# A change to a kernel

A Trainium2 kernel in Tile. Each change is traced through the code before it is run; then its result is given, and at the end why.

## The inputs

From the reference program:

~~~python
D_MODEL = 1024
BATCH = 1
SEQ = 512
DEPTH = 1
GRID_W = 64
HEAD_DIM = 64
N_Q_HEADS = 8
N_KV_HEADS = 2
GQA_GROUP = N_Q_HEADS // N_KV_HEADS
ATTN_W = N_Q_HEADS * HEAD_DIM
KV_W = N_KV_HEADS * HEAD_DIM
Q_BLOCK = 128
ROPE_THETA = 10000.0
SSD_HEAD_DIM = 64
SSD_HEADS = 8
SSD_W = SSD_HEADS * SSD_HEAD_DIM
SSD_GROUPS = 2
HEADS_PER_GROUP = SSD_HEADS // SSD_GROUPS
D_STATE = 64
D_CONV = 7
CONV_CH = SSD_W + 2 * SSD_GROUPS * D_STATE
CHUNK = 128
SPLIT_SIZES = (ATTN_W, KV_W, KV_W, SSD_W, CONV_CH, 2 * SSD_HEADS, 2 * D_MODEL)
IN_PROJ = sum(SPLIT_SIZES)
N_EXPERT_GROUPS = 4
EXPERTS_PER_GROUP = 4
N_EXPERTS = N_EXPERT_GROUPS * EXPERTS_PER_GROUP
TOP_K_IN_GROUP = 2
D_EXPERT = 512
EPS = 1e-6
kernel_name = "hybrid_gqa_ssd_hiermoe_block"
_drawn_inputs = setup_inputs
def setup_inputs(seed: int = 0) -> dict:
    key = jax.random.key(seed)
    ks = jax.random.split(key, 24)
    f32 = jnp.float32
    L = DEPTH
    def nrm(k, shape, fan_in):
        return jax.random.normal(k, shape, f32) * (fan_in ** -0.5)
    def gain(k, shape):
        return 1.0 + 0.02 * jax.random.normal(k, shape, f32)
    dt0 = jnp.exp(jax.random.uniform(ks[9], (L, 2, SSD_HEADS), f32, math.log(1e-3), math.log(1e-1)))
    dt_bias = dt0 + jnp.log(-jnp.expm1(-dt0))
    return {
        "x": jax.random.normal(ks[0], (BATCH, SEQ, D_MODEL), f32),
        "norm_mix_w": gain(ks[1], (L, D_MODEL)),
        "w_in": nrm(ks[2], (L, D_MODEL, IN_PROJ), D_MODEL),
        "b_gate": 0.02 * jax.random.normal(ks[3], (L, 2 * D_MODEL), f32),
        "q_norm_w": gain(ks[4], (L, HEAD_DIM)),
        "k_norm_w": gain(ks[5], (L, HEAD_DIM)),
        "w_attn_o": nrm(ks[6], (L, ATTN_W, D_MODEL), ATTN_W),
        "conv_w": nrm(ks[7], (L, D_CONV, CONV_CH), D_CONV),
        "conv_b": 0.02 * jax.random.normal(ks[8], (L, CONV_CH), f32),
        "dt_bias": dt_bias,
        "a_log": jnp.log(jax.random.uniform(ks[10], (L, 2, SSD_HEADS), f32, 1.0, 16.0)),
        "d_skip": 1.0 + 0.1 * jax.random.normal(ks[11], (L, SSD_HEADS), f32),
        "ssd_norm_w": gain(ks[12], (L, SSD_W)),
        "w_ssd_o": nrm(ks[13], (L, SSD_W, D_MODEL), SSD_W),
        "w_out": nrm(ks[14], (L, D_MODEL, D_MODEL), D_MODEL),
        "norm_ffn_w": gain(ks[15], (L, D_MODEL)),
        "w_router_group": nrm(ks[16], (L, D_MODEL, N_EXPERT_GROUPS), D_MODEL),
        "b_router_group": 0.01 * jax.random.normal(ks[17], (L, N_EXPERT_GROUPS), f32),
        "w_router_expert": nrm(ks[18], (L, D_MODEL, N_EXPERTS), D_MODEL),
        "b_router_expert": 0.01 * jax.random.normal(ks[19], (L, N_EXPERTS), f32),
        "w1": nrm(ks[20], (L, N_EXPERTS, D_MODEL, D_EXPERT), D_MODEL),
        "w3": nrm(ks[21], (L, N_EXPERTS, D_MODEL, D_EXPERT), D_MODEL),
        "w2": nrm(ks[22], (L, N_EXPERTS, D_EXPERT, D_MODEL), D_EXPERT),
    }
def setup_inputs(seed=0):
    import zlib
    import numpy as np
    out = dict(_drawn_inputs(seed))
    spreads = {}
    factors = {'b_gate': 4.849,
     'q_norm_w': 8.0,
     'k_norm_w': 8.0,
     'norm_ffn_w': 2.86,
     'b_router_group': 4.088,
     'b_router_expert': 8.0}
    for name, (base, spread) in spreads.items():
        noise = np.random.default_rng([zlib.crc32(name.encode()), seed]).standard_normal(out[name].shape)
        drawn = base * np.exp(spread * noise) if base else spread * noise
        out[name] = __import__('jax').numpy.asarray(drawn.astype(out[name].dtype))
    for name, factor in factors.items():
        out[name] = (out[name] * factor).astype(out[name].dtype)
    return out
~~~

## The kernel

This version passes the check below. Parts that the changes do not touch are left out, as marked.

~~~python
import math
from collections import deque
from contextlib import ExitStack
import numpy as np
import concourse.bass as bass
import concourse.tile as tile
from concourse import mybir
from concourse._compat import with_exitstack
F32 = mybir.dt.float32
F32R = mybir.dt.float32r
BF16 = mybir.dt.bfloat16
I32 = mybir.dt.int32
AF = mybir.ActivationFunctionType
ALU = mybir.AluOpType
AX = mybir.AxisListType
PSUM = bass.MemoryType.PSUM
P = 128
S = 512
D = 1024
NT = S // P
KD = D // P
NH = 8
HD = 64
# ... lines 24 to 26 left out
C_ID, C_IO, C_TOK, C_TC = 0, 128, 256, 260
C_TF, C_TB, C_TS = 268, 396, 524
# ... lines 29 to 46 left out
DLAT = 1.0
URGENT = -2000
SAME = {"dve": 0.13, "act": 0.06, "pool": 0.06}
PSB = {"mm": 2, "sc": 3, "tp": 2, "ac": 1}
CAP = 96
RN = 32
NR = CAP // RN
NQ = 4
# ... lines 55 to 60 stand in the diff
TABLE = 1.28
PL = -1486
PWO = -1166
PWE = 4323
# ... lines 65 to 69 left out
PGP = 1500
# ... lines 71 to 73 left out
def constants():
# ... lines 75 to 77 left out
    c[:, C_TF:C_TF + P] = p[:, None] <= p[None, :]
    c[:, C_TB:C_TB + P] = p[:, None] >= p[None, :]
    c[:, C_TS:C_TS + P] = p[:, None] < p[None, :]
    c[:, C_IO:C_IO + P] = p[None, :]
# ... lines 82 to 88 stand in the diff
    ang_r = (tok // 64).astype(np.float32)[:, None] * inv[None, :]
    ang_c = (tok % 64).astype(np.float32)[:, None] * inv[None, :]
    cos = np.concatenate([np.cos(ang_r)] * 2 + [np.cos(ang_c)] * 2, axis=1)
    sin = np.concatenate([-np.sin(ang_r), np.sin(ang_r), -np.sin(ang_c), np.sin(ang_c)], axis=1)
# ... lines 93 to 95 left out
class Late:
    def __init__(self, make, *a, **kw):
        self.make, self.tile = lambda: make(*a, **kw), None
# ... lines 99 to 102 left out
class Plan:
    def __init__(self, engines, pools):
        self.free, self.todo, self.tag, self.busy, self.table = dict(engines), [], None, {}, None
        self.pools = {k: [0.0] * n for k, n in pools.items()}
    def job(self, engine, us, emit, after=(), take=(), free=(), prio=0, lat=None, tab=None, duty=1.0):
        j = [engine, us, emit, list(after), list(take), list(free), prio, len(self.todo), None,
             LAT if lat is None else lat, self.tag, tab, duty]
        self.todo.append(j)
        return j
    def chain(self, engine, steps, after=(), take=(), free=(), prio=0):
        for i, (us, f, *e) in enumerate(steps):
            after = [self.job(e[0] if e else engine, us, f, after, take if i == 0 else (),
                              free if i == len(steps) - 1 else (), prio, tab=e[1] if len(e) > 1 else None)]
        return after[0]
    def release(self, j, names):
        j[5] += names
    def give(self, names, after):
        return self.job("any", 0.0, lambda: None, after, free=names, lat=0.0)
# ... lines 121 to 179 left out
def tile_block(ctx: ExitStack, tc: tile.TileContext, x, norm_mix_w, w_in, b_gate, q_norm_w, k_norm_w,
# ... lines 181 to 184 left out
    V, A, T, G = nc.vector, nc.scalar, nc.tensor, nc.gpsimd
    x, out = x[0], out[0]
    ctx.enter_context(tc.manual_schedule(engines={nc.sync.engine}))
    cp = ctx.enter_context(tc.tile_pool(name="cp", bufs=1))
    tiny = ctx.enter_context(tc.tile_pool(name="tiny", bufs=2))
    rawp = ctx.enter_context(tc.tile_pool(name="rawp", bufs=NB_RAW))
    whl = ctx.enter_context(tc.tile_pool(name="whl", bufs=NB_WHL))
    psp = ctx.enter_context(tc.tile_pool(name="psp", bufs=2, space=PSUM))
    h2_d = tc.dram_tile([S, D], F32, name="h2_d")
# ... lines 194 to 197 left out
    def pool(name, side=None):
        st = ExitStack()
        p = st.enter_context(tc.tile_pool(name=name, bufs=1, side=side, reuse_waits="tile"))
        return p, st
    def alloc(pl_, tag, kb, bufs):
        def f(nm, dt=F32, pat=None, **kw):
# ... lines 204 to 207 left out
    def rsqrt(y, v, n, eps=EPS):
        st = [(0.2, lambda: G.tensor_scalar(v, v, eps, None, op0=ALU.add), "pool")] if eps else []
        return st + [(0.3 + 0.165 * n, lambda: G.tensor_tensor(y, v, mhalf[:, 0:n], op=ALU.pow), "pool")]
    whl2, lp, wcount = [], [], [0]
# ... lines 212 to 226 left out
    ap1 = ctx.enter_context(tc.tile_pool(name="ap1", bufs=1, reuse_waits="tile"))
    a8 = alloc(ap1, "a8", 8, 4)
    qp, qp_x = pool("qp")
    a4 = alloc(qp, "a4", 4, NA4)
    def a2(nm, dt=F32, pat=None, **kw):
# ... lines 232 to 236 left out
    job = plan.job
# ... lines 238 to 240 left out
        if nm not in t_:
# ... lines 242 to 252 left out
    cst = cp.tile([P, C_TF], F32, name="cst")
# ... lines 254 to 293 left out
        j_ = job("pool", 1.03, lambda a=a, b=b, src=src: prm_load(a, b, src), prio=-800)
# ... lines 295 to 324 left out
    for i, nm in enumerate(LOADS.split()):
        kind, n = nm[0], int(nm[1:])
# ... lines 327 to 333 left out
        j_ = job("pe", 0.107, lambda: warm(1), [j_fv] + [j_] * (n > 0), ["ac"] * (n == 0), ["ac"] * (n == WARM - 1), prio=-50)
# ... lines 335 to 348 left out
        G.tensor_tensor(xts[t], xts[t], nmw, op=ALU.mult)
# ... lines 350 to 362 left out
    j_ = None
    for t in range(NT):
        o = PN[t]
        j_ = job("act", 1.04, lambda t=t: n_sq(t), [ld["x%d" % t]], prio=o)
        if t in POOLX:
            k_ = job("pool", 2.3, lambda t=t: n_w(t), [j_, ld["c3"]], prio=o + 1)
        j_ = plan.chain("dve", n_rs(t), [j_], prio=o)
# ... lines 370 to 385 left out
    def kv_lo(i):
        V.tensor_tensor(t_["kv", i][1], t_["kvr", i], t_["kv", i][0].bitcast(F32), op=ALU.subtract)
    def q_whi(i):
        w_ = [tl("qw%s%d" % (x_, i // 2), g8, F32R, K8, k=4) for x_ in "hl"]
        t_["qw", i] = [x_[:, i % 2 * 2:i % 2 * 2 + 2, :] for x_ in w_]
        A.activation(t_["qw", i][0], t_["qr", i], AF.Copy)
    def q_wlo(i):
        V.tensor_tensor(t_["qw", i][1], t_["qr", i], t_["qw", i][0].bitcast(F32), op=ALU.subtract)
# ... lines 394 to 404 left out
    def kv_lo_out(t):
        bk = t_["kvb", t]
        V.tensor_tensor(v_s[:, t, :, 64:128], bk[:, 128:256].rearrange("p (g d) -> p g d", g=2),
                        v_s[:, t, :, 0:64].bitcast(F32), op=ALU.subtract)
        V.tensor_tensor(dtr[:, t, :], bk[:, 256:272], prm[:, 0:16], op=ALU.add)
# ... lines 410 to 419 left out
        j_ = job("act", 0.77, lambda i=i: kv_hi(i), [ld["k%d" % i]], prio=PKV + i)
        j_w["k", i] = job("dve", 0.92, lambda i=i: kv_lo(i), [j_], free=["raw"], prio=PKV + i)
    for i in range(4):
        j_ = job("act", 0.95, lambda i=i: q_whi(i), [ld["q%d" % i]], prio=PQW + i)
# ... lines 424 to 427 left out
        j_ = None
# ... lines 429 to 432 left out
        k_ = job("act", 0.32, lambda t=t: kv_hi_out(t), [j_], prio=o)
        kvo = job("dve", 0.3, lambda t=t: kv_lo_out(t), [k_, j_prm[0]], free=["sc"], prio=o)
        done["dtr"] = done.get("dtr", []) + [kvo]
        j_ = None
# ... lines 437 to 447 left out
    def rope_w():
        wv_ = prm[:, 32:160].rearrange("p (j a b c) -> p j a b c", j=2, a=2, b=2)
        st = [(0.2, lambda: G.tensor_scalar(prm[:, 32:96], prm[:, 32:96], 1.0 / math.sqrt(HD), None, op0=ALU.mult))]
        st += [(0.2, lambda b=b: G.tensor_copy(wsw.rearrange("p j (a b c) -> p j a b c", a=2, b=2)[:, :, :, b, :],
                                               wv_[:, :, :, 1 - b, :])) for b in range(2)]
        for j in range(2):
            for src, b0, dst in ((prm[:, 32 + 64 * j:96 + 64 * j], 0, wc), (wsw[:, j, :], 256, ws)):
                st.append((0.65, lambda src=src, b0=b0, dst=dst, j=j: G.tensor_tensor(
                    dst[:, j], cs_t[:, b0:b0 + 256].rearrange("p (t d) -> p t d", t=NT),
                    src.unsqueeze(1).to_broadcast([P, NT, HD]), op=ALU.mult)))
        return st
# ... lines 459 to 461 left out
    def rows_t():
        t_["pst"] = bank("tp", "pst")
        T.transpose(t_["pst"][:, :P], rows, ident)
    def rows_out():
# ... lines 466 to 478 stand in the diff
    j_rope = plan.chain("pool", rope_w(), [j_prm[2], j_prm[3], ld["c0"]], prio=PR)
    j_ = job("dve", 0.3, skip_w, [ld["rows"], ld["c2"]], prio=-120)
    j_ = job("pe", 0.11, rows_t, [j_], ["tp"], prio=-120)
    j_pc = job("dve", 0.2, rows_out, [j_], free=["tp"], prio=-120)
# ... lines 483 to 488 left out
    def k_rs(t):
        return [(0.74, lambda: V.reduce_sum(ssq[:, t, :], t_["sq", t].rearrange("p (h d) -> p h d", d=HD), axis=AX.X))
# ... lines 491 to 508 left out
    def k_add(t):
        V.tensor_tensor(qkr[t], qkr[t], t_["rt", t], op=ALU.add)
# ... lines 511 to 513 left out
        j_ = job("act", 0.63, lambda t=t: k_sq(t), [raw_q[t]], ["qa"], prio=o)
        j_ = plan.chain("dve", k_rs(t), [j_], free=["qa"], prio=o)
        j_ = job("dve", 0.74, lambda t=t: k_mul(t), [j_], prio=o)
        j_ = job("dve", 0.94, lambda t=t: k_rot(t), [j_, j_rope], ["qa"], prio=o)
        j_ = job("dve", 0.8, lambda t=t: k_cos(t), [j_], prio=o)
        qk.append(job("dve", 0.74, lambda t=t: k_add(t), [j_], free=["qa"], prio=o))
    plan.give(["a2", "a2"], qk)
    xT, x_tok, St, Sa = [Late(a8, n, F32, K4, k=4) for n in ("xT", "x_tok", "St", "Sa")]
# ... lines 522 to 526 left out
    attT_h, attT_l, ssdT_h, ssdT_l = [Late(a8, n, F32R, K4, k=4) for n in ("attT_h", "attT_l", "ssdT_h", "ssdT_l")]
# ... lines 528 to 535 left out
    def weights(i):
        kind, m = chunks[i]
        def load():
            raw = t_["raw", i] = r4("wc_r%d" % i, F32, K8, k=KD)
            if kind == "m":
                nc.sync.dma_start(raw[:, 0:4, :], wo_v[:, :, m * P:(m + 1) * P])
                nc.sync.dma_start(raw[:, 4:8, :], wa_v[:, :, m * P:(m + 1) * P])
            else:
                nc.sync.dma_start(raw, w_in_v[:, :, base[kind] + m * P:base[kind] + (m + 1) * P])
# ... lines 545 to 547 left out
        def lo():
            h_, l_ = t_["w", i]
            V.tensor_tensor(l_, t_.pop(("raw", i)), h_.bitcast(F32), op=ALU.subtract)
        j_ = last["raw"] = job("dma", 1.46, load, [last["raw"]] if i else [], take=["raw"], prio=i, lat=DLAT)
        j_ = last["hi"] = job("act", 0.95, hi, [j_] + ([last["hi"]] if i else []), ["whl"], prio=PW[0] + i)
        lo_j[i] = job("dve", 1.14, lo, [j_], free=["raw"], prio=PW[1] + i)
    def stream(i):
        kind, m = chunks[i]
        for k in range(KD):
            def unit(k=k):
                if k == 0 or (kind == "m" and k == 4):
                    t_["b", i] = t_.get(("b", i), []) + [bank("mm", "b%d_%d" % (i, k))]
                wh, wl = t_["w", i]
                if kind == "m":
# ... lines 562 to 602 left out
        j_ = job("act", 1.14, head, [u, j_pc], ["a2"], ["mm"], prio=i)
        for qs in ((0, 1), (2, 4), (5, 6)):
            j_ = job("dve", 1.45, lambda qs=qs: taps(*qs), [j_], free=["a2"] if qs[1] == 6 else [], prio=i)
        j_ = done["silu"] = job("act", 0.52, silu, [j_], prio=i, tab="silu")
# ... lines 607 to 613 left out
    for i, (kind, m) in enumerate(chunks):
        weights(i)
    plan.tag = None
    def t64(nm, f=NT * 16):
# ... lines 618 to 634 left out
    def sp_log():
        u, r, s_, z_, pl = [lambda i=i: sf(i) for i in range(5)]
        st = [(0.1, lambda: V.tensor_scalar(r(), u(), 2.0, None, op0=ALU.add)),
# ... lines 638 to 664 left out
        V.tensor_tensor(wend, wend, dt, op=ALU.mult)
# ... lines 666 to 669 left out
        V.tensor_scalar(at_s, t_["pat"][:64, :P], -1.0, None, op0=ALU.mult)
    j_ = job("dve", 0.14, sp_abs, done["dtr"], ["a2"], prio=PD)
    j_ = job("act", 0.26, sp_exp, [j_, j_prm[1]], prio=PD, tab="exp")
    j_ = plan.chain("dve", sp_log(), [j_], free=["a2"], prio=PD)
    j_ = job("pe", 0.6, sp_sum, [j_, ld["c1"]], ["sc"], prio=PD)
# ... lines 675 to 677 left out
    j_ = job("pe", 0.11, sp_at, [j_an], ["sc"], prio=PD)
    j_ = job("dve", 0.2, sp_st, [j_], free=["sc"], prio=PD)
    j_ = job("pool", 1.03, lambda: G.dma_start(at_d, at_s), [j_], prio=0)
    done["at"] = job("any", 0.0, lambda: None, [j_], lat=2.3)
    def head_t(tiles, j, nm):
        pt = psp.tile([P, 512], F32R, tag="tp", name=nm, bufs=PSB["tp"])
# ... lines 684 to 687 left out
        k_ = t_["kd", t] = a2("kd%d" % t, F32R, "p (g j a d) -> p g j a d", g=2, j=2, a=2)
# ... lines 689 to 691 left out
        k_ = t_["kd", t]
# ... lines 693 to 702 left out
        j_ = job("act", 0.4, lambda t=t: key_hi(t), [qk[t]], ["a2"], prio=PK + t)
# ... lines 704 to 719 left out
    for i, (kind, m) in enumerate(chunks[:n_in]):
# ... lines 721 to 738 left out
    def state(c, g):
        st = t_["st", c, g] = bank("sc", "st%d_%d" % (c, g))
# ... lines 741 to 759 left out
        j_ = job("dve", 0.6, lambda c=c: state_in(c, 0), xd + [done["wend"]], ["a4"], prio=100 + c)
        j_ = job("dve", 0.6, lambda c=c: state_in(c, 1), [j_], prio=100 + c)
# ... lines 762 to 838 left out
            V.scalar_tensor_tensor(yT[:, m, cs], xT[:, m, cs], pc[:, m:m + 1], t_["py", c][:, m * P:(m + 1) * P],
                                   op0=ALU.mult, op1=ALU.add)
# ... lines 841 to 863 left out
        j_ = []
# ... lines 865 to 868 left out
        j_ = job("act", 0.293 * (8 - SEGV), lambda u=u_: ssd_seg(u, True), wait, ["a4"], [] if SEGV else ["ab"], prio=o)
# ... lines 870 to 872 left out
        j_ = job("act", 0.52, lambda u=u_: ssd_e2(u), [j_ld, j_se], prio=o, tab="exp")
        j_e = job("dve", 0.6, lambda u=u_: ssd_ec(u), [j_, done["cd"]], prio=o + 1)
        j_ = job("pe", 0.21, lambda u=u_: ssd_cb(u), [done["x", 5], done["x", 4], j_ab, ld["c1"]], ["sc"], prio=o)
        j_ = job("dve", 0.34, lambda u=u_: ssd_mask(u), [j_], ["cbm"], ["sc"], prio=o)
        j_ = done["mix"] = job("dve", 1.14, lambda u=u_: ssd_mix(u), [j_, j_se], free=["cbm"], prio=o)
# ... lines 878 to 880 left out
        j_ = job("pe", 1.6, lambda u=u_: ssd_out(u), [j_, j_e, j_x] + ca[0, c] + ca[1, c], ["tp"] if g == 0 else [],
                 ["eb", "a4"] + (["a2"] if g else []), prio=o)
# ... lines 883 to 906 left out
    j_ = job("act", 0.48, y_cp, yd, ["a2"], ["ac"], prio=150)
    j_ = job("pe", 0.43, y_tr, [j_], ["sc"], ["a2"], prio=150, duty=0.5)
    j_ = plan.chain("dve", y_norm(), [j_], free=["sc"], prio=150)
# ... lines 910 to 915 left out
        j_ = job("act", 0.61, lambda m=m: y_hi(m), [sd[m]], prio=PY)
# ... lines 917 to 943 left out
        nm = t_["nm", u] = tiny.tile([P, 1], F32, tag="nm", name="nm%d" % u, bufs=8)
# ... lines 945 to 996 left out
        j_ = job("pe", 0.22, lambda h=h: q_t(h), [qdj[i], qdj[i + 1]] + prev, ["tp"], ["a4", "a4"] if h % 4 == 3 else [],
                 prio=200 + 4 * h - 6)
# ... lines 999 to 1016 left out
        j_ = job("act", 0.48, lambda h=h: out_copy(h), [j_], ["a2"], prio=o)
        j_ = job("dve", 0.6, lambda h=h: out_add(h), [j_], ["a2"] if h % 2 == 0 else [], ["ac", "a2"], prio=o)
# ... lines 1019 to 1045 left out
        j_ = job("dve", 0.6, lambda m=m: m_add(m), [j_s, j_a], prio=500 + i)
        j_ = job("act", 0.52, lambda m=m: m_hi(m), [j_], prio=500 + i)
        done["m", m] = job("dve", 0.6, lambda m=m: m_lo(m), [j_], prio=500 + i)
    ebufs = deque()
# ... lines 1050 to 1062 left out
    j_ra = job("any", 0.0, room_a, [last["u"]], free=["whl"] * 2, lat=0.0)
# ... lines 1064 to 1099 left out
    j_nfc = job("dma", 0.3, lambda: nc.sync.dma_start(nfc, norm_ffn_w[0].rearrange("(p k) -> p k", k=KD)), [j_ra], prio=980,
                lat=DLAT)
# ... lines 1102 to 1112 left out
        j_ = last[take] = job("dma", 1.46, load, deps + [last[take]] if take in last else deps, [take], prio=prio, lat=DLAT)
        j_ = last["hi"] = job("act", 0.95, hi, [j_, last["hi"]], ["whl"], prio=sp)
# ... lines 1115 to 1167 left out
    def topk(t0, t1):
# ... lines 1169 to 1173 left out
        def beats(i):
            p_, b_ = pr()[:, s5], beat()[:, s5]
            pi_ = p_[:, :, i:i + 1].to_broadcast([P, n5, 3 - i])
# ... lines 1177 to 1184 left out
        st = [(0.08 + 0.02 * n, lambda: V.reduce_max(mx5()[:, s5], lv(), axis=AX.X)),
# ... lines 1186 to 1216 left out
    def oh_first(t):
        V.tensor_tensor(oh0()[:, t, :].rearrange("p (j i) -> p j i", j=4), iota[:, 0:RN].unsqueeze(1).to_broadcast([P, 4, RN]),
                        slot[:, t, :].rearrange("p (j q) -> p j q", q=NQ)[:, :, 0:1].to_broadcast([P, 4, RN]), op=ALU.is_equal)
# ... lines 1220 to 1232 left out
    def weigh():
# ... lines 1234 to 1237 left out
        def by_q(a):
            return a.rearrange("p t (j q) -> p t q j", q=NQ)
        def rcv(i):
            return rc[:, :, :, 2:18].rearrange("p t q (j i) -> p t q j i", i=4)[:, :, :, :, i]
        return [(0.14, lambda: V.tensor_tensor(cw, prv()[:, :, 4:20], mk, op=ALU.mult)),
                (0.10, lambda: V.reduce_max(gv(), prv()[:, :, 0:4], axis=AX.X)),
                (0.14, lambda: V.reduce_sum(wsum(), cw, axis=AX.X)),
# ... lines 1245 to 1248 left out
                (0.14, lambda: V.tensor_tensor(by_q(df()), by_q(cw), rcv(0), op=ALU.subtract)),
                (0.10, lambda: V.tensor_copy(rcv(1), by_q(df()))),
                (0.14, lambda: V.tensor_tensor(by_q(df()), by_q(df()), rcv(1), op=ALU.subtract)),
# ... lines 1252 to 1262 left out
    job("act", 0.09, lambda: A.activation(sqj()[:, 0:1], mhalf[:, 0:1], AF.Exp), [j_ra], prio=930, tab="exp")
    j_ = None
# ... lines 1265 to 1271 left out
    def after_add(t, nh, prio):
        j_ = job("dve", 0.6, lambda: x2_add(t, nh), j0[t] + [j_x2[t]], free=["mm" if nh or t < 2 else "sc"], prio=prio)
        s_ = job("act", 0.61, lambda: x2_sq(t, nh), [j_, j_ra], prio=prio + 1)
        k_ = job("pe", 0.43, lambda: u_t(t, nh), [j_], ["tp"], prio=prio, duty=0.5)
        k_ = job("act", 0.48, lambda: u_out(t, nh), [k_, j_ra], ["u"], ["tp"], prio=prio)
        k_ = job("pe", 0.29, lambda: logits(t, nh), [k_, j_wr] + jl[-1:] + (lgc[t - 2:t - 1] if nh and t > 1 else []), ["sc", "ac"] if not jl else [], ["u"], prio=prio)
# ... lines 1278 to 1283 left out
        w_ = job("act", 0.65, lambda: u_w(t, nh), [j_] + j_x2, prio=prio + (2 if t < NT - 1 or nh == 0 else 8))
        return j_, s_, k_, w_
    jl, js, j_lg, j_h2, j_st, lgc, lgd = [], {}, [], [], [], [], []
    for t in range(NT):
        js[t] = [after_add(t, 0, 600 + t)]
    j_top, j_slot, w1_, j_base = {}, {}, [[] for _ in range(4)], []
    for t in range(NT):
        o = PL + 10 * t
# ... lines 1292 to 1296 left out
        j_ = job("pool", 1.03, lambda t=t: x2_store(t), [js[t][1][0]], prio=o + 5)
        j_st.append(job("dma", 1.46, lambda: None, [j_], prio=-500, lat=DLAT))
        j_r = plan.chain("dve", u_rs(t), [js[t][0][1], js[t][1][1]], prio=o)
        j_lg.append(job("dve", 0.15, lambda t=t: lg_t(t), [j_r, js[t][1][2], j_wl], prio=o))
        j_ = job("pool", 1.03, lambda t=t: h2_store(t), [js[t][0][3], js[t][1][3]], prio=o + 1)
        j_h2.append(job("dma", 1.46, lambda: None, [j_], prio=-500, lat=DLAT))
        for t0, t1 in TG:
            if t1 == t + 1:
                j_ = plan.chain("dve", topk(t0, t1), j_lg[t0:t1] + [j_beat], prio=o)
                for t2 in range(t0, t1):
# ... lines 1307 to 1309 left out
                    j_slot[t2] = job("dve", 0.08, lambda t=t2: pos_b(t), [a_, k_], prio=o)
                    if t2 == NT - 2:
                        k_ = job("pe", 0.05, base_mm, [j_top[i] for i in range(NT - 1)] + [k_], prio=o + 2)
                        j_base.append(job("dve", 0.08, base_out, [k_], prio=o + 2))
    plan.give(["sc"], lgc)
    for kq in range(4):
# ... lines 1316 to 1322 stand in the diff
                               [j_, js[t][0][3], js[t][1][3]] + pgj[kb], ["sc"] if t == h == 0 else [], prio=PGP, duty=0.9)]
                pgt[t] += pgj[kb]
    j_ = plan.chain("dve", weigh(), [j_top[t] for t in range(NT)], prio=720)
    j_w5 = j_
    j_tab = job("act", 0.09, lambda: A.activation(sqj()[:, 0:1], mhalf[:, 0:1], AF.Silu), [j_top[NT - 1]], prio=0, tab="silu")
    j_ = job("pe", 0.1, counts, [j_top[t] for t in range(NT)], prio=800)
    job("dve", 0.1, lambda: V.scalar_tensor_tensor(cnt, low, -float(OFF), t_["plt"][:, 144:160], op0=ALU.add, op1=ALU.add),
        [j_, j_slot[NT - 1]], free=["ac"], prio=800)
# ... lines 1331 to 1333 left out
    ohp = [cp.tile([P, NT, P], BF16, name="oh_%d" % r) for r in range(NR)]
    TH = [Late(h8, "TH%d" % i, F32, "p (a k s) -> p a k s", a=2, k=KD) for i in range(NR)]
    GS = [Late(a8, "GS%d" % i, F32, "p (a n) -> p a n", a=2) for i in range(2)]
    YS = [Late(lambda nm, i=i: whl.tile([P, 1024], F32, tag=("hi", "lo")[i % 2], name=nm), "YS%d" % i) for i in range(4)]
    def T_(q, r):
        i = (q % 2) * NR + r
        return TH[i // 2][:, i % 2]
    GX = Late(h8, "GX", F32, "p (a n) -> p a n", a=2)
    def g_buf(r):
        return GS[0][:, r, :] if r < 2 else GX[:, 0, :]
# ... lines 1344 to 1347 left out
    def y_buf(r):
        return YS[r][:, :]
    def s_buf(r):
# ... lines 1351 to 1356 stand in the diff
        for t in YS:
            t[:, 0:512]
    def s_oh(q, r, t0=0, t1=NT):
        n = t1 - t0
        V.tensor_tensor(oh_(q, r)[:, t0:t1].rearrange("p t (j i) -> p t j i", j=4),
                        iota[:, r * RN:(r + 1) * RN].unsqueeze(1).unsqueeze(1).to_broadcast([P, n, 4, RN]),
                        slot[:, t0:t1].rearrange("p t (j q) -> p t j q", q=NQ)[:, :, :, q:q + 1].to_broadcast([P, n, 4, RN]),
                        op=ALU.is_equal)
    def s_mm(nm, q, rs, n):
        t_["pi", nm] = bank("tp", "pi" + nm)
        for r in rs:
            for t in range(NT):
                T.matmul(t_["pi", nm][:, r * NC_:r * NC_ + n], lhsT=oh_(q, r)[:, t, :], rhs=rc[:, t, q, 0:n], start=(t == 0),
                         stop=(t == NT - 1))
    def pi_(nm):
        return t_["pi", nm][:, 0:NC_ * NR].rearrange("p (r c) -> p r c", r=NR)
    def s_ix(nm, q, rs):
# ... lines 1374 to 1399 stand in the diff
        for j in range(4):
            T.transpose(pt[:, j * P:(j + 1) * P], src[:, g[3] * 4 + j, :], ident)
    def turned(g, on_v):
# ... lines 1403 to 1431 left out
    def spent(x_, q, kk):
        for j in range(4):
            t_.pop(("raw", x_, q, kk, j))
            ebufs.append(t_.pop(("buf", x_, q, kk, j), r4))
    def by_k(a):
        return a.rearrange("n (p k) -> n k p", k=4)
    def g_silu(q, r):
        A.activation(s_buf(r).rearrange("n (k p) -> n k p", k=4), by_k(t_["p", "u", q, r]), AF.Silu, scale=ri[q][:, r:r + 1])
    def g_mul(q, r):
# ... lines 1441 to 1447 stand in the diff
        nc.sync.dma_start(t_[("raw",) + key], src)
    def source(x_, e, kk):
        if x_ in "uv":
            return (w1v if x_ == "u" else w3v)[e][:, kk * 2:kk * 2 + 2, :]
        return w2v[e][:, kk:kk + 1, :].rearrange("p k (a n) -> p (k a) n", a=2)
    def more(make, nm, after):
        t = Late(make, nm, F32, "p (a n) -> p a n", a=2)
        job("any", 0.0, lambda: ebufs.extend(halves(t)), after, free=["e"] * 2, lat=0.0)
    wo_all = [j for t in range(NT) for j in j0[t]] + [j for kq in range(4) for j in w1_[kq]]
    j_rooms = job("any", 0.0, rooms, wo_all, lat=0.0)
    uts = [js[t][n][i] for t in range(NT) for n in range(2) for i in (2, 3)]
    pgs = pgj[0] + pgj[1]
    for i in range(2):
        more(g8, "EXx%d" % i, [j for t in (2 * i, 2 * i + 1) for n in range(2) for j in js[t][n]] + j_st[2 * i:2 * i + 2])
    more(a8, "EXr0", uts + [j_rooms])
    more(a8, "EXr1", uts + pgs + [j_w5, j_tab, j_rooms])
    for i in range(2):
        more(g8, "EXu%d" % i, j_h2[2 * i:2 * i + 2] + (pgt[0] + pgt[1], pgt[2])[i])
    phases = [("u", 0), ("v", 0), ("u", 1), ("w", 0), ("v", 1), ("u", 2), ("w", 1), ("v", 2), ("u", 3), ("w", 2), ("v", 3), ("w", 3)]
    at = {ph: 2000 + 100 * i for i, ph in enumerate(phases)}
    jw, jT, jti, jri, jtu, jpi, jsT, jy, jmul, jgx, jm, jg_ = {}, {}, {}, {}, {}, {}, {}, {}, {}, {}, {}, []
    for x_, q in phases:
        for kk in range(4):
            for j in range(4):
                key = (x_, q, kk, j)
# ... lines 1473 to 1480 stand in the diff
                       prio=o - 4 + (0 if r else 19)) for t0, n in ((0, NT - 1), (NT - 1, 1))] for r in rs]
        else:
            oh = [[job("dve", 0.6, lambda r=r: s_oh(q, r), [j_slot[t] for t in range(NT)] + [j_rooms] * (q % 2) + (jti.get(q - 2, [])[:1]),
                       prio=o)] for r in rs]
        if q == 0:
            k_ = job("pe", 0.4, lambda: s_mm("a", q, rs[1:], 2), oh[1] + oh[2], ["tp"], prio=o, duty=0.1)
            jx = job("dve", 0.2, lambda: s_ix("a", q, rs[1:]), [k_], free=["tp"], prio=o)
        nm = "q%d" % q
        k_ = jpi[q] = job("pe", 0.5, lambda: s_mm(nm, q, rs, NC_), sum(oh, []) + [j_w5] + ([jx] if q == 0 else []), ["tp"], prio=o + 5 * (q == 0), duty=0.1)
        j_ = k_
        if q:
            jx = j_ = job("dve", 0.2, lambda: s_ix(nm, q, rs), [k_], prio=o)
        tis = []
        def step(i):
# ... lines 1495 to 1506 stand in the diff
    def turn_jobs(prio, tags, groups):
        dep, take, free = [], list(tags), []
        for x_, q, r, kb in groups:
            if x_ == "t":
                dep.append(jgx[q, r])
                take += ["T"] * (kb == 0)
                free += ["G"] * kb
# ... lines 1514 to 1516 left out
        k_ = jtu[groups[0]] = job("pe", 0.44 * len(groups) + 0.2, lambda: [turn(g, tag) for g, tag in zip(groups, tags)], dep, take, free, prio=prio, duty=0.5)
# ... lines 1518 to 1529 left out
    for kb in range(2):
        jT[0, 0, kb] = job("act" if kb else "dve", 1.0 if kb else 0.7, lambda kb=kb: first_out(kb), pgj[kb] + [j_rooms, j_nfc],
                           ["T"] * (kb == 0), ["sc"], prio=400)
    def up_jobs(x_, q, prev, rs=tuple(range(NR))):
        o, tags = at[x_, q] + 30 * (q == 0 and rs[0] > 0), ("sc", "sc", "sc") if x_ == "v" else ("mm", "mm", "ac")
        nk = KD
        order_ = [(r, k) for k in range(nk) for r in rs]
        if (x_, q) == ("v", NQ - 1):
            order_.sort(key=lambda o_: o_ if o_[1] >= nk - 2 else (-1, o_[1]))
        for n, (r, k) in enumerate(order_):
            dep = [jw[x_, q, k // 2, j] for j in range(4)] + [jT[q, r, k // 4]] + prev
            end = (r, k % 2) == (NR - 1, 1)
# ... lines 1542 to 1547 left out
            if k == nk - 1:
                p_ = o - 1500
                if x_ == "u":
                    jmul[q, r] = job("act", 0.6, lambda r=r: g_silu(q, r), prev + [j_top[NT - 1], jri[q, 0]], ["s"], [tags[r]], prio=p_, tab="silu")
# ... lines 1552 to 1554 left out
    def y_jobs(q, r, h, k, tag, o, prev):
        end = (r, h) == (NR - 1, "1")
# ... lines 1557 to 1562 left out
        if k == 3:
# ... lines 1564 to 1566 left out
            if hi:
                k_ = job("pool", 1.03, lambda: scatter(q, r), [jy[q, r, 0], jy[q, r, 1]] + jsc[-1:], prio=o)
                jsc.append(job("dma", 1.3, lambda: None, [k_], free=["ys"], prio=-400, lat=6.0))
        return prev
    def y_ev(h, q, r, hi):
        o, i, w_ = y_buf(r)[:, hi * 512:(hi + 1) * 512], t_["p", h, q, r], ti[q][:, r:r + 1]
        if hi:
            V.tensor_scalar(o, i, w_, None, op0=ALU.mult)
        else:
            A.activation(o, i, AF.Copy, scale=w_)
    for q in range(NQ):
        sl_jobs(q)
    u_, v_ = [[at[x_, q] for q in range(NQ)] for x_ in "uv"]
    prev, jsc = [], []
# ... lines 1581 to 1587 stand in the diff
    turn_jobs(v_[0] + 34, ("tp", "tp", "mm", "mm"), tg(1, 0) + tg(1, 1))
    turn_jobs(v_[0] + 40, ("tp", "tp", "mm"), tg(1, 2) + sg_(0, 0))
    for x_, q in phases[2:]:
        if x_ == "u":
            prev = up_jobs(x_, q, prev)
            s_ = sg_(q - 1, 0, 1, 2)[q == 1:]
            if q < NQ - 1:
                turn_jobs(u_[q] + 6, ("tp", "tp", "sc", "sc", "sc")[q == 1:], s_ + tg(q + 1, 0))
                turn_jobs(u_[q] + 14, ("tp", "tp", "sc", "sc"), tg(q + 1, 1) + tg(q + 1, 2))
            else:
                turn_jobs(u_[q] + 6, ("tp", "tp", "sc"), s_)
        elif x_ == "v":
            prev = up_jobs(x_, q, prev)
            for r in range(NR) if q == NQ - 1 else ():
                turn_jobs(v_[q], ("tp",), sg_(q, r))
        else:
            ks = [(k, h, r) for k in range(4) for h in "01" for r in range(NR)]
            tags = (("sc", "mm"), ("sc", "mm"), ("sc", "ac"))
            if q == NQ - 1:
                ks.sort(key=lambda o_: o_[2])
                tags = (("mm", "mm"), ("ac", "sc"), ("sc", "sc"))
            for n, (k, h, r) in enumerate(ks):
                prev = y_jobs(q, r, h, k, tags[r][int(h)], at[x_, q] + n, prev)
    plan.run()
    order.close()
    nxi = cp.tile([P, NE + 1], I32, name="nxi")
    nxf = cp.tile([P, NE + 1], F32, name="nxf")
    V.tensor_scalar(nxf[:, 0:NE], cnt, CAP + 0.5, None, op0=ALU.is_gt)
    for th in [CAP * i + 0.5 for i in (2, 3, 4, 5)]:
        V.scalar_tensor_tensor(nxf[:, 0:NE], cnt, th, nxf[:, 0:NE], op0=ALU.is_gt, op1=ALU.add)
    V.reduce_sum(nxf[:, NE:NE + 1], nxf[:, 0:NE], axis=AX.X)
    V.tensor_copy(nxi, nxf)
    tab = cp.tile([P, NE, 2 * NT], F32, name="tab")
    V.tensor_copy(tab[:, :, 0:NT], slot.rearrange("p t e -> p e t"))
    V.tensor_copy(tab[:, :, NT:], cw.rearrange("p t e -> p e t"))
    nc.scalar.dma_start(tab_d.rearrange("e p j -> p e j"), tab)
    cur = cp.tile([P, 2 * NT], F32, name="cur")
    rcx = cp.tile([P, NT, 8], BF16, name="rcx")
# ... lines 1626 to 1632 stand in the diff
    def xround(e):
        V.tensor_scalar(cur[:, 0:NT], cur[:, 0:NT], -float(CAP), None, op0=ALU.add)
        V.tensor_tensor(ohx, iota[:, :N].unsqueeze(1).to_broadcast([P, NT, N]),
                        cur[:, 0:NT].unsqueeze(2).to_broadcast([P, NT, N]), op=ALU.is_equal)
# ... lines 1637 to 1649 stand in the diff
            pt = bank("tp", "ptx%d" % k0)
            for j in range(4):
                T.transpose(pt[:, j * P:j * P + N], src[:N, k0 + j, :], ident[:N, :N])
            return pt.rearrange(K4, k=4)[:, :, :N]
        for k0 in (0, 4):
            V.tensor_tensor(tx[:, k0:k0 + 4, :N], turn(g.rearrange("n (k p) -> n k p", k=KD), k0),
                            nfc[:, k0:k0 + 4].unsqueeze(2).to_broadcast([P, 4, N]), op=ALU.mult)
        ex = [w[bass.ds(e, 1)].rearrange("o p k f -> p (o k) f") for w in (w1v, w3v, w2v)]
# ... lines 1658 to 1661 left out
        def product(w_, lh, nk, cols, tag, nm):
            b_ = bank(tag, nm)
            for kk in range(nk // 2):
                raw = xpiece("%s_%d" % (nm, kk), w_[:, kk * 2:kk * 2 + 2, cols])
                for k in range(2):
                    T.matmul(b_[:N, :], lhsT=lh[:, kk * 2 + k, :N], rhs=raw[:, k, :], start=kk + k == 0,
                             stop=(kk + 1) * 2 == nk and k == 1)
            return b_
        sk = s_[:N].rearrange("n (k p) -> n k p", k=4)
        A.activation(sk, by_k(product(ex[0], tx, KD, slice(0, DE), "mm", "pux")[:N]), AF.Silu, scale=fxx[:N, 3:4])
        V.scalar_tensor_tensor(sk, by_k(product(ex[1], tx, KD, slice(0, DE), "mm", "pvx")[:N]), fxx[:N, 3:4], sk,
                               op0=ALU.mult, op1=ALU.mult)
        A.activation(sT[:, :, :N], turn(s_.rearrange("n (k p) -> n k p", k=4), 0), AF.Copy)
# ... lines 1675 to 1681 stand in the diff
            with tc.If(nx_e > 0):
                nc.sync.dma_start(cur, tab_d[bass.ds(e, 1)].rearrange("o p j -> p (o j)"))
                V.tensor_copy(rcx[:, :, 0:2], rc[:, :, 0, 0:2])
                V.tensor_copy(rcx[:, :, 5:8], rc[:, :, 0, 18:21])
                V.tensor_copy(rcx[:, :, 2], cur[:, NT:])
                V.tensor_tensor(dfx, cur[:, NT:], rcx[:, :, 2], op=ALU.subtract)
                V.tensor_copy(rcx[:, :, 3], dfx)
                V.tensor_tensor(dfx, dfx, rcx[:, :, 3], op=ALU.subtract)
# ... lines 1690 to 1695 left out
def kernel(**inputs):
    import concourse.bacc as bacc
    from concourse.bass_utils import run_bass_kernel_spmd
    nc = bacc.Bacc("TRN2", target_bir_lowering=False, num_devices=1)
    arrays, args = {}, []
    vals = {n: np.ascontiguousarray(inputs[n]) for n in _INS}
    vals["consts"] = constants()
# ... lines 1703 to 1710 stand in the diff
~~~

## The check

Each version is built for the chip and then run in the instruction-level simulator with its race detector on. The run must end, and the outputs must be finite and agree with the reference within bounds. A version can fail by a data race, a semaphore race, a deadlock, NaN or inf, wrong values, a read of memory that it has not written, or a refusal by the build. The simulator fills memory that was never written with NaN and refuses most reads of bytes that still belong to an earlier tile. Tile gives a tile its slot at its first write; tiles of one tag take their slots in the order in which the code first writes them, while other ready work may be reordered; a deadlock over slots is found when the kernel is built.

## Change 1, to the kernel above

~~~diff
--- before.py
+++ after.py
@@ -55,6 +55,7 @@
 NC_ = 21
 LATG = 5.0
 OFF = 2048
+NONE = 4096
 TG = ((0, 2), (2, 3), (3, 4))
 WARM = 36
 TICK = 10.24 / 3
@@ -82,7 +83,7 @@
     for t in range(NT):
         c[:, C_TOK + t] = t * P + p
         c[:, C_TC + 2 * t] = p
-        c[:, C_TC + 2 * t + 1] = t * P
+        c[:, C_TC + 2 * t + 1] = t * P - NONE
     tok = np.arange(S)
     half = HD // 2
     inv = (np.float32(10000.0) ** (-np.arange(0, half, 2, dtype=np.float32) / np.float32(half))).astype(np.float32)
@@ -466,13 +467,11 @@
         V.tensor_copy(pc, t_["pst"][:, :R_N])
     rc = cp.tile([P, NT, NQ, NC_], BF16, name="rc")
     msk = cp.tile([P, 4], F32, name="msk")
-    spare = cp.tile([P, 1], F32, name="spare")
     tsb = cp.tile([P, P], BF16, name="tsb")
     def router_c():
         V.tensor_copy(rc[:, :, :, 0:2],
                       cst[:, C_TC:C_TC + 8].rearrange("p (t j) -> p t j", j=2).unsqueeze(2).to_broadcast([P, NT, NQ, 2]))
         V.reduce_sum(msk, ident.rearrange("p (j i) -> p j i", j=4), axis=AX.X)
-        V.tensor_scalar(spare, cst[:, C_TOK:C_TOK + 1], float(S), None, op0=ALU.add)
         V.tensor_copy(tsb, tris)
         V.reduce_sum(sel, ident.rearrange("p (q c) -> p c q", q=4)[:, 0:20, :], axis=AX.X)
     aexp = qp.tile([P, 16], F32, tag="aexp", name="aexp")
@@ -1316,7 +1315,7 @@
         plan.give(["whl"], w1_[kq])
     pgj, pgt = {0: [], 1: []}, [[], [], []]
     for t in range(NT - 1):
-        j_ = job("dve", 0.17, lambda t=t: oh_first(t), [j_slot[t]], prio=PGP)
+        j_ = job("dve", 0.17, lambda t=t: oh_first(t), [j_slot[t]], prio=-1000)
         for kb in range(2):
             for h in range(2):
                 pgj[kb] = [job("pe", 0.29 + 0.22 * (t == h == 0), lambda t=t, kb=kb, h=h: pg_first(t, kb, (2 * h, 2 * h + 1)),
@@ -1351,6 +1350,8 @@
         return (YS[3][:, 0:512], YS[3][:, 512:1024], GS[1][:, 0, 0:512])[r]
     def sT_(r):
         return (GS[1][:, 0, 512:1024], GS[1][:, 1, 0:512], GS[1][:, 1, 512:1024])[r].rearrange(K4, k=4)
+    def clear(r):
+        G.memset(g_buf(r), 0.0)
     def rooms():
         for t in TH + GS + [GX]:
             t[:, 0]
@@ -1374,26 +1375,22 @@
         if q not in ix:
             ix[q] = tiny.tile([P, NR], I32, tag="ix", name="ix%d" % q, bufs=NQ)
         a, b = rs[0], rs[-1] + 1
-        V.tensor_scalar(ix[q][:, a:b], pi_(nm)[:, a:b, 0], 0.0, None, op0=ALU.add)
+        V.tensor_scalar(ix[q][:, a:b], pi_(nm)[:, a:b, 0], float(NONE), None, op0=ALU.add)
         V.tensor_tensor(ix[q][:, a:b], ix[q][:, a:b], pi_(nm)[:, a:b, 1], op=ALU.add)
-    ix, ti, sx, ri = {}, {}, {}, {}
+    ix, ti, ri = {}, {}, {}
     def s_ti(nm, q):
         tiny_ = lambda n, sh, dt=F32, bufs=2: tiny.tile([P] + sh, dt, tag=n, name="%s%d" % (n, q), bufs=bufs)
         w_, own = tiny_("w_", [NR, 4, 4]), tiny_("own", [NR, 4])
-        ti[q], sx[q], fx = tiny_("ti", [NR], F32, NQ), tiny_("sx", [NR], I32, NQ), tiny_("fx", [NR])
+        ti[q] = tiny_("ti", [NR], F32, NQ)
         ri[q] = tiny_("ri", [NR], F32, NQ)
         st = [lambda: V.reduce_sum(ri[q], pi_(nm)[:, :, 18:21], axis=AX.X)]
         st += [lambda r=r: V.tensor_tensor(w_[:, r], pi_(nm)[:, r, 2:18].rearrange("p (j i) -> p j i", i=4),
                                           msk.unsqueeze(2).to_broadcast([P, 4, 4]), op=ALU.mult) for r in range(NR)]
-        st += [lambda: V.tensor_copy(fx, pi_(nm)[:, :, 0]),
-               lambda: V.tensor_tensor(fx, fx, pi_(nm)[:, :, 1], op=ALU.add),
-               lambda: V.reduce_sum(own, w_.rearrange("p r j i -> p r i j"), axis=AX.X),
-               lambda: V.reduce_sum(ti[q], own[:, :, 0:3], axis=AX.X),
-               lambda: V.scalar_tensor_tensor(fx, fx, spare[:, 0:1], own[:, :, 3], op0=ALU.subtract, op1=ALU.mult),
-               lambda: V.tensor_scalar(sx[q], fx, spare[:, 0:1], None, op0=ALU.add)]
+        st += [lambda: V.reduce_sum(own, w_.rearrange("p r j i -> p r i j"), axis=AX.X),
+               lambda: V.reduce_sum(ti[q], own[:, :, 0:3], axis=AX.X)]
         return [(0.09, f) for f in st]
     def gather(g, i):
-        G.indirect_dma_start(g, None, h2_d, bass.IndirectOffsetOnAxis(ap=i, axis=0))
+        G.indirect_dma_start(g, None, h2_d, bass.IndirectOffsetOnAxis(ap=i, axis=0), bounds_check=S - 1, oob_is_err=False)
     def turn(g, tag):
         pt = t_["pt", g] = bank(tag, "pt%s%d_%d" % (g[0], g[1], g[2] * 2 + g[3]))
         src = g_buf(g[2]).rearrange("n (k p) -> n k p", k=KD) if g[0] == "t" else s_buf(g[2]).rearrange("n (k p) -> n k p", k=4)
@@ -1441,7 +1438,8 @@
         s_ = s_buf(r).rearrange("n (k p) -> n k p", k=4)
         V.scalar_tensor_tensor(s_, by_k(t_["p", "v", q, r]), ri[q][:, r:r + 1], s_, op0=ALU.mult, op1=ALU.mult)
     def scatter(q, r):
-        G.indirect_dma_start(out, bass.IndirectOffsetOnAxis(ap=sx[q][:, r:r + 1], axis=0), y_buf(r), None, compute_op=ALU.add)
+        G.indirect_dma_start(out, bass.IndirectOffsetOnAxis(ap=ix[q][:, r:r + 1], axis=0), y_buf(r), None, bounds_check=S - 1,
+                             oob_is_err=False, compute_op=ALU.add)
     def eload(key, src):
         t_[("buf",) + key] = ebufs.popleft()
         t_[("raw",) + key] = t_[("buf",) + key]("%s%d_%d_%d" % key, F32, K8, k=2)
@@ -1473,8 +1471,9 @@
                 jw[key] = last["e"] = job(
                     "dma", 1.29, lambda key=key: eload(key, source(key[0], 4 * key[3] + key[1], key[2])),
                     [j_rq] + ([last["e"]] if "e" in last else []), ["e"], prio=1000 + len(jw), lat=DLAT)
+    jcl = [job("pool", 0.9, lambda r=r: clear(r), [j_rooms], prio=PL + 40 + r) for r in (1, 2, 0)]
     def sl_jobs(q):
-        o = (700, at["u", 0] + 8, at["v", 0] + 38, at["v", 0] + 39)[q]
+        o = (700, at["v", 0] + 32, at["v", 0] + 38, at["v", 0] + 39)[q]
         rs = list(range(NR))
         if q == 0:
             oh = [[job("dve", 0.17 * n, lambda r=r, t0=t0, n=n: s_oh(q, r, t0, t0 + n), [j_slot[t] for t in range(t0, t0 + n)],
@@ -1495,12 +1494,12 @@
             if not tis:
                 tis.extend(s_ti(nm, q))
             tis[i][1]()
-        for i in range(NR + 7):
-            j_ = jri[q, i] = job("dve", 0.09, lambda i=i: step(i), [j_], free=["tp"] if i == NR + 6 else [], prio=o + 6 * (q == 0))
+        for i in range(NR + 3):
+            j_ = jri[q, i] = job("dve", 0.09, lambda i=i: step(i), [j_], free=["tp"] if i == NR + 2 else [], prio=o + 6 * (q == 0))
         jti[q] = [k_, j_]
         for r in rs:
             if (q, r) != (0, 0):
-                k_ = job("pool", 1.03, lambda r=r: gather(g_buf(r), ix[q][:, r:r + 1]), [jx, j_rooms] + j_h2 + jg_[-1:],
+                k_ = job("pool", 1.03, lambda r=r: gather(g_buf(r), ix[q][:, r:r + 1]), [jx, j_rooms] + j_h2 + jcl + jg_[-1:],
                          ["G"], prio=o + r)
                 jg_.append(k_)
                 jgx[q, r] = job("dma", 1.3, lambda: None, [k_], prio=-500, lat=LATG)
@@ -1581,7 +1580,7 @@
     for x_ in "uv":
         prev = up_jobs(x_, 0, prev, (0,))
     turn_jobs(v_[0] + 6, ("tp", "tp", "sc", "sc"), [("t", 0, r, kb) for kb in range(2) for r in (1, 2)])
-    for q in (2, 3):
+    for q in (1, 2, 3):
         jpi[q][3].append(jtu["t", 0, 1, 0])
     for x_ in "uv":
         prev = up_jobs(x_, 0, prev, (1, 2))
@@ -1626,7 +1625,6 @@
     dfx = cp.tile([P, NT], F32, name="dfx")
     ohx = ohp[0][:, :, 0:CAP]
     ixx = cp.tile([P, 1], I32, name="ixx")
-    sxx = cp.tile([P, 1], I32, name="sxx")
     fxx = cp.tile([P, 4], F32, name="fxx")
     tot = nc.values_load(nxi[0:1, NE:NE + 1], min_val=0, max_val=80)
     N = CAP
@@ -1637,13 +1635,9 @@
         pi = bank("ac", "pix")
         for t in range(NT):
             T.matmul(pi[:N, 0:8], lhsT=ohx[:, t, :], rhs=rcx[:, t, :], start=(t == 0), stop=(t == NT - 1))
-        V.tensor_scalar(ixx[:N], pi[:N, 0:1], pi[:N, 1:2], None, op0=ALU.add)
-        V.tensor_scalar(fxx[:N, 0:1], pi[:N, 0:1], pi[:N, 1:2], spare[:N, 0:1], op0=ALU.add, op1=ALU.subtract)
+        V.tensor_scalar(ixx[:N], pi[:N, 0:1], pi[:N, 1:2], float(NONE), op0=ALU.add, op1=ALU.add)
         V.reduce_sum(fxx[:N, 1:2], pi[:N, 2:5], axis=AX.X)
         V.reduce_sum(fxx[:N, 3:4], pi[:N, 5:8], axis=AX.X)
-        V.tensor_scalar(fxx[:N, 2:3], fxx[:N, 1:2], 0.0, None, op0=ALU.is_gt)
-        V.tensor_tensor(fxx[:N, 0:1], fxx[:N, 0:1], fxx[:N, 2:3], op=ALU.mult)
-        V.tensor_scalar(sxx[:N], fxx[:N, 0:1], spare[:N, 0:1], None, op0=ALU.add)
         g, tx, s_, sT, y_ = g_buf(0), T_(0, 0), s_buf(0), sT_(0), y_buf(0)
         gather(g[:N], ixx[:N, 0:1])
         def turn(src, k0):
@@ -1675,7 +1669,8 @@
         for h in range(2):
             hs = slice(h * 512, (h + 1) * 512)
             A.activation(y_[:N, hs], product(ex[2], sT, 4, hs, "sc", "pyx%d" % h)[:N], AF.Copy, scale=fxx[:N, 1:2])
-        G.indirect_dma_start(out, bass.IndirectOffsetOnAxis(ap=sxx[:N, 0:1], axis=0), y_[:N], None, compute_op=ALU.add)
+        G.indirect_dma_start(out, bass.IndirectOffsetOnAxis(ap=ixx[:N, 0:1], axis=0), y_[:N], None, bounds_check=S - 1,
+                             oob_is_err=False, compute_op=ALU.add)
     with tc.If(tot > 0):
         with tc.For_i(0, NE) as e:
             nx_e = nc.values_load(nxi[0:1, bass.ds(e, 1)], min_val=0, max_val=5)
@@ -1703,8 +1698,8 @@
     for name, a in vals.items():
         arrays["in_%s_dram" % name] = a
         args.append(nc.dram_tensor("in_%s_dram" % name, a.shape, mybir.dt.from_np(a.dtype), kind="ExternalInput").ap())
-    args.append(nc.dram_tensor("out_0_dram", (1, S + P, D), F32, kind="ExternalOutput").ap())
+    args.append(nc.dram_tensor("out_0_dram", (1, S, D), F32, kind="ExternalOutput").ap())
     with tile.TileContext(nc) as tc:
         tile_block(tc, *args)
     r = run_bass_kernel_spmd(nc, [arrays], core_ids=[0])
-    return r.results[0]["out_0_dram"][:, :S]
+    return r.results[0]["out_0_dram"]
~~~

### Trace

1. Hunks in order.
 - `NONE = 4096` is a new constant.
 - `c[:, C_TC + 2 * t + 1]` becomes `t * P - NONE`, copied as BF16 into `rc[:, :, :, 0:2]`.
 - `spare` and its write are removed.
 - The `oh_first` jobs go from prio PGP to -1000.
 - `clear(r)` is new: a Pool memset of `g_buf(r)`.
 - `s_ix` adds NONE to column 0. `s_ti` loses `fx` and `sx`. `gather` gains `bounds_check=S - 1, oob_is_err=False`.
 - `scatter` takes its index from `ix[q][:, r:r + 1]` instead of `sx[q][:, r:r + 1]`, with a bounds check.
 - The `jcl` jobs are added, and the q = 1 prio becomes `at["v", 0] + 32`.
 - The step loop is `range(NR + 3)`, and gathers also depend on `jcl`.
 - `for q in (1, 2, 3)` adds a dependency to `jpi[1]`.
 - `sxx` is removed, `ixx` gets NONE and serves both the gather and the scatter of `xround`.
 - `out_0_dram` shrinks from S + P to S rows, and the result is no longer sliced.

2. Number format. The new constants are -4096, -3968, -3840 and -3712, which are -32, -31, -30 and -29 times 128. Each fits the 8 significant bits of BF16, and p up to 127 does too. A used slot sums p and t * 128 - 4096 through a one-hot column. Token 300 gives 44 and -3840, so 44 + 4096 - 3840 = 300. An empty slot gives 0 + 4096 + 0 = 4096, above S - 1 = 511. The encoding holds, including the int32 intermediate 4140.

3. Step count. The `s_ti` list is now 1 (`ri`) + 3 (`w_` products) + 2 (`own`, `ti`) = 6 entries, and `range(NR + 3)` runs i = 0 to 5. The last trip, i = NR + 2 = 5, frees "tp". Before, 1 + 3 + 6 = 10 matched NR + 7. The loop closes. `ti[q]` is written at i = 5, the end of the chain held in `jti[q]`; the dependencies of `y_ev` are in lines left out.

4. Are skipped gather rows left uninitialised? `clear(1)`, `clear(2)` and `clear(0)` memset `g_buf(r)` over all 128 partitions, and every gather job lists `jcl`. Later rounds leave an older, finite row in an empty slot. For an empty slot `ri` is a one-hot sum of zeros, so `AF.Silu, scale=ri` gives silu(0) = 0, and its row is skipped by the scatter. The memset is on Pool to SBUF; the Trainium skill's GPSIMD page lists memset as an ordinary operation, and PSUM is not involved. That closes.

5. Slots of the cleared tiles. `GS[0]` and `GX` are now first written by the memset, after `j_rooms`, which waits for `wo_all`. `rooms` touches `TH + GS + [GX]` before that, and `first_out` also waits on `j_rooms`. Earlier tenants of h8 are in lines left out, so the printed lines show no cycle and no more can be said.

6. The scatter's index. The old operand `sx[q]` was written whole by `V.tensor_scalar(sx[q], fx, spare[:, 0:1], ...)`, all three columns for every q. The new operand is `ix[q]`, whose only writers are the two lines in `s_ix`, over `[:, a:b]` with `a, b = rs[0], rs[-1] + 1`. The tag "ix" has `bufs=NQ` = 4, so each q keeps its own tile and no reuse hazard arises. Which columns does each q write?
 - q = 1: `if q:` runs `s_ix(nm, q, rs)` with rs = [0, 1, 2], so a = 0, b = 3: all columns.
 - q = 2 and q = 3: likewise all columns.
 - q = 0: the only call is `jx = job("dve", 0.2, lambda: s_ix("a", q, rs[1:]), [k_], ...)` with rs[1:] = [1, 2], so a = 1, b = 3. The later call sits under `if q:` and is skipped.
 Column 0 of `ix[0]` is therefore not written by `s_ix`.

7. Does something else write `ix[0][:, 0:1]`? `s_mm("q0", 0, rs, NC_)` does produce the sums for r = 0 in PSUM, but the six remaining `s_ti` steps write only `ri`, `w_`, `own` and `ti`. The removed `fx` and `sx` steps were what turned columns 0 and 1 of that bank into the row index for r = 0. The gather loop has `if (q, r) != (0, 0)`, because the block (0, 0) is formed by `pg_first` matmuls and needed no gather index; that explains why the column was never filled. No printed line fills it.

8. Is `scatter(0, 0)` really issued? In the "w" branch, `ks` runs over `for k in range(4) for h in "01" for r in range(NR)`, with q = 0 and r = 0 included. At k = 3, h = "1", `y_jobs` adds `job("pool", 1.03, lambda: scatter(q, r), [jy[q, r, 0], jy[q, r, 1]] + jsc[-1:], ...)`. That call reads `ix[0][:, 0:1]` on 128 partitions as the offsets of an indirect DMA. The bytes belong to the "ix" slot of the first tile and were never written, so they hold the simulator's fill. If that pattern passed as an int32, a large value would be skipped by the bounds check and the first 32 slots of each of four experts would be lost. The read comes before either consequence.

9. The other hunks.
 - `jpi[q][3].append(jtu["t", 0, 1, 0])` for q = 1: that turn depends on gathers (0, 1) and (0, 2), which need the "a" product and `jcl`, not `jpi[1]`. No cycle appears.
 - The moved `oh_first` prio keeps its dependency `j_slot[t]`.
 - In `xround`, `ixx[:N]` is written whole before the gather and the scatter. `V.tensor_scalar(ixx[:N], pi[:N, 0:1], pi[:N, 1:2], float(NONE), ...)` takes one PSUM tensor and one pointer scalar; the Trainium skill's PSUM page says pointer scalars do not count toward the one-PSUM-input limit, so this is legal.
 - Empty rows carry 4096, so the smaller `out` with 512 rows is not overrun by valid indices. `spare` and `sxx` have no reader left in the printed lines.

10. Weighing. The encoding, the loop counts, the clears and the extra rounds hold. One fault is certain on every schedule: `scatter(0, 0)` takes its row indices from column 0 of `ix[0]`, which `s_ix("a", 0, [1, 2])` leaves untouched. The forecast is a refusal at that read of unwritten memory; wrong values from a dropped block would be the second possibility, if the fill passed as an out-of-range index.

Verdict before the run: it reads memory that it has not written, or goes out of bounds (chance of passing: 4 in 100).

### Result

The version read memory that it had not written, or went out of bounds.

~~~text
RuntimeError: Attempt to read data for sbuf tensor ix0_3820 (id: 478) accessed memory that's uninitialized
~~~

## Trying a fix

Steps 6 to 8 found it: the tensor ix0 in the message is the q = 0 index tile, whose column 0 `scatter(0, 0)` reads. A repair must form that index from bank "q0", before `jri[0, 0]` and ahead of the step that frees "tp".

~~~diff
--- before.py
+++ after.py
@@ -1487,7 +1487,7 @@
         nm = "q%d" % q
         k_ = jpi[q] = job("pe", 0.5, lambda: s_mm(nm, q, rs, NC_), sum(oh, []) + [j_w5] + ([jx] if q == 0 else []), ["tp"], prio=o + 5 * (q == 0), duty=0.1)
-        j_ = k_
+        j_ = job("dve", 0.2, lambda: s_ix(nm, q, rs if q else rs[:1]), [k_], prio=o + 6 * (q == 0))
         if q:
-            jx = j_ = job("dve", 0.2, lambda: s_ix(nm, q, rs), [k_], prio=o)
+            jx = j_
         tis = []
         def step(i):
~~~

For q = 0 the new job writes `ix[0][:, 0:1]` from sums that `s_mm("q0", ...)` has produced, and every `s_ti` step follows it. The gathers read columns 1 and 2, so nothing overlaps, and no bank is added. `jri[0, 0]` precedes `g_silu(0, 0)` and likely the scatter. Remaining risks are a shifted schedule over left-out jobs and a fault hidden in the cleared buffers or bounds-checked DMAs; passing is likely. Chance of passing: 85 in 100.

The patched version passed the check.

The run confirms that the patched version passes, though not on a chip. The patch cures the fault and gives up no part of the change; the q = 0 `s_ti` steps now wait for one more job. "A repair must form that index from bank "q0", before `jri[0, 0]`" is too strict: a later step before "tp" is freed, or r = 0 added to the "a" product, would do. "likely the scatter" rests on left-out lines.

## Why change 1 failed

The rule that unwritten bytes may as a rule not be read comes from the check and its message; the missing write comes from the code. Before the change `scatter` read `sx[q]`, written over all three columns, and the only block whose column lacked an index was never gathered. A chip would be harmed (not run): leftover bytes would serve as row indices, so block (0, 0) would be dropped or added to wrong rows.

The trace in hindsight. The forecast was right, and for the real cause. Step 6 decided it by working out a and b for each q; step 7 ruled out another printed writer and step 8 showed that the read is issued.

Recounted: 1 + 3 + 2 = 6 steps against NR + 3 = 6, 1 + 3 + 6 = 10 against NR + 7, and 44 + 4096 - 3840 = 300. Steps 2, 3, 6, 7 and 8 hold.

Step 3 left the dependencies of `y_ev`, and step 5 the tenants of h8, to left-out lines. Step 8's dropped-block consequence is not run. The first result confirms the unwritten read. That the patched version passed with the new encoding, the clears and the bounds checks kept supports their closings in the simulator only.

To carry over. When a consumer is moved to another tile, list which columns the writers of that tile fill for each loop value, above all where an `if q:` or `rs[1:]` left out a column that the earlier readers never needed.
